# A change to a kernel

A Trainium2 kernel in raw Bass. Each change is traced through the code before it is run; then its result is given, and at the end why.

## The inputs

From the reference program:

~~~python
D_MODEL = 1024
BATCH = 1
SEQ = 1024
DEPTH = 1
DEC_BATCH = 8
DEC_SEQ = 8
PAST_LEN = 256
PAGE_SIZE = 128
MIX = D_MODEL
HEAD_DIM = 64
NSA_WIDTH = D_MODEL // 2
NSA_HEADS = NSA_WIDTH // HEAD_DIM
NSA_KV_HEADS = 2
NSA_GROUP = NSA_HEADS // NSA_KV_HEADS
NSA_BLOCK = 64
NSA_TOPK = 16
WINDOW = 512
N_NSA_KV = 6
DN_WIDTH = D_MODEL // 4
DN_HEADS = DN_WIDTH // HEAD_DIM
DN_DK = HEAD_DIM
DN_DV = HEAD_DIM
DN_CONV_W = 4
DN_CHUNK = 64
DN_CONV_DIM = 3 * DN_WIDTH
S5_WIDTH = D_MODEL - NSA_WIDTH - DN_WIDTH
S5_GROUP_CH = 16
S5_GROUPS = S5_WIDTH // S5_GROUP_CH
S5_STATE = 64
D_FF = 4 * D_MODEL
Q_BLOCK = 128
NORM_EPS = 1e-6
BIG = 1e9
NEG_INF = -1e30
SPLIT_WIDTHS = (NSA_WIDTH, N_NSA_KV * NSA_KV_HEADS * HEAD_DIM, NSA_HEADS * 3,
                3 * DN_WIDTH, DN_HEADS, DN_HEADS, DN_WIDTH, S5_WIDTH)
IN_WIDTH = sum(SPLIT_WIDTHS)
kernel_name = 'hymba_nsa_gdn_s5_decode_step'
~~~

## The kernel

This version passes the check below. Parts that the changes do not touch are left out, as marked.

~~~python
from contextlib import ExitStack
import numpy as np
import concourse.bass as bass
from concourse import mybir
P = 128
F32 = mybir.dt.float32
F32R = mybir.dt.float32r
I32 = mybir.dt.int32
ALU = mybir.AluOpType
ACT = mybir.ActivationFunctionType
AX = mybir.AxisListType
D = 1024
KT = D // P
# ... lines 14 to 26 left out
KV = 768
KCMP, VCMP, KSEL, VSEL, KWIN, VWIN = (c * P for c in range(6))
SMALL = 24 + 8 + 256
TOKEN_CHUNKS = 4
# ... lines 31 to 35 left out
FG = 256
# ... lines 37 to 104 left out
        self.eng, self.sem, self.n = eng, sem, 0
# ... lines 106 to 109 left out
class Memory:
    pass
def two_names(nc, stack, name, shape, **place):
    with nc.sbuf_tensor(f"{name}_raw", shape, F32, **place) as raw:
        pass
    return raw, stack.enter_context(nc.sbuf_tensor(f"{name}_lo", shape, F32R, **place))
def norm_transpose(nc, m, name, gain, outT, source, load):
    with ExitStack() as ctx:
        sb = lambda n, s: ctx.enter_context(nc.sbuf_tensor(f"{name}_{n}", s, F32))
        sem = m.sem
# ... lines 120 to 122 left out
        whole = sb("whole", [P, 2, KT, P])
        junk = sb("junk", [P, D])
        stat = sb("stat", [P, 4, TILES])
        gainT = sb("gain", [P, KT])
# ... lines 127 to 130 left out
        vec, hi_made, lo_made = sem(f"{name}_vec"), sem(f"{name}_hi_made"), sem(f"{name}_lo_made")
# ... lines 132 to 134 left out
        with nc.Block() as block:
# ... lines 136 to 151 left out
            def _(act):
# ... lines 153 to 159 left out
                def split(t):
                    n = ROWS[t]
                    act.wait_ge(evacuated, 2 * (t + 1))
                    act.activation(hiT[:, :, t * P:t * P + n], whole[:, t % 2, :, :n], ACT.Copy).then_inc(hi_made, 1)
                square(0)
                for t in range(TILES):
# ... lines 166 to 170 left out
                    if t >= 2:
                        split(t - 2)
                split(TILES - 2)
                split(TILES - 1)
            @block.vector
            def _(dve):
                link = Link(dve, vec)
                def subtract(t):
                    n = ROWS[t]
                    dve.wait_ge(hi_made, t + 1)
                    dve.tensor_tensor(loT[:, :, t * P:t * P + n], whole[:, t % 2, :, :n], hiT[:, :, t * P:t * P + n],
                                      ALU.subtract).then_inc(lo_made, 1)
                def evacuate(t):
                    dve.wait_ge(turned, t + 1)
                    if t >= 2:
                        dve.wait_ge(lo_made, t - 1)
# ... lines 187 to 192 left out
                for t in range(TILES):
# ... lines 194 to 203 left out
                    if t >= 3:
                        subtract(t - 3)
                    if t:
                        evacuate(t - 1)
                subtract(TILES - 3)
                evacuate(TILES - 1)
                subtract(TILES - 2)
                subtract(TILES - 1)
            @block.tensor
            def _(pe):
                for t in range(TILES):
# ... lines 215 to 217 left out
                    for k in range(KT):
# ... lines 219 to 222 left out
class InputNorm:
    def __init__(self, nc, m, stack, slots, xn, junk, gain):
        self.m, self.slots, self.xn, self.junk, self.gain = m, slots, xn, junk, gain
        sem = lambda n: m.sem(f"ln1_{n}")
        self.stat = stack.enter_context(nc.sbuf_tensor("ln1_stat", [P, 4, TILES], F32))
        self.gainT = stack.enter_context(nc.sbuf_tensor("ln1_gainT", [P, KT], F32))
# ... lines 229 to 231 left out
        self.normed, self.turned, self.hi_made, self.lo_made = sem("normed"), sem("turned"), sem("hi_made"), sem("lo_made")
# ... lines 233 to 252 left out
    def scalar(self, act, round_weights):
# ... lines 254 to 257 left out
        for t in range(TILES + 2):
# ... lines 259 to 263 left out
            if t >= 2:
                h = t - 2
                act.wait_ge(self.turned, h + 1)
                act.activation(m.hT2[0][:, :, h * P:h * P + ROWS[h]], self.banks(h), ACT.Copy).then_inc(self.hi_made, 1)
            if t == 3:
                round_weights(0)
    def vector(self, dve, rest_of_weights):
        link = Link(dve, self.vec)
        stat = self.stat
        def low(t):
            cols = slice(t * P, t * P + ROWS[t])
            dve.wait_ge(self.hi_made, t + 1)
            dve.tensor_tensor(self.m.hT2[1][:, :, cols], self.banks(t), self.m.hT2[0][:, :, cols], ALU.subtract).then_inc(self.lo_made, 1)
        def variance(t):
            n = ROWS[t]
            dve.wait_ge(self.squared, t + 1)
            dve.tensor_scalar(stat[:n, 1, t:t + 1], stat[:n, 0, t:t + 1], 1.0 / D, EPS, ALU.mult, ALU.add).then_inc(self.var_ready, 1)
        variance(0)
        for t in range(TILES):
            n = ROWS[t]
            if t + 1 < TILES:
                variance(t + 1)
            dve.wait_ge(self.std_ready, t + 1)
            link(dve.reciprocal(stat[:n, 3, t:t + 1], stat[:n, 2, t:t + 1]))
            if t == 0:
                dve.wait_ge(self.gain_made, 1)
            if t >= 2:
                dve.wait_ge(self.turned, t - 1)
            dve.scalar_tensor_tensor(self.xn[:n, t % 2, :], self.slots[t][:n], stat[:n, 3, t:t + 1], self.gain[:n],
                                     ALU.mult, ALU.mult).then_inc(self.normed, 1)
            if t >= 2:
                low(t - 2)
            if t == 4:
                rest_of_weights(0)
        low(TILES - 2)
        low(TILES - 1)
    def spread_gain(self, pe):
        m = self.m
        pe.wait_ge(self.gain_loaded, 16)
        for k in range(KT):
            last = pe.matmul(m.ps[:, 4 + k // 4, (k % 4) * P:(k % 4) * P + P], self.gainT[:, k:k + 1].to_broadcast([P, P]),
                             m.ident[:], start=True, stop=True)
        last.then_inc(self.gain_spread, 1)
    def turn(self, pe, t):
        n = ROWS[t]
        pe.wait_ge(self.normed, t + 1)
        if t >= 2:
            pe.wait_ge(self.lo_made, t - 1)
        for k in range(KT):
            last = pe.transpose(self.m.ps[:, 2 * (t % 2) + k // 4, (k % 4) * P:(k % 4) * P + n],
                                self.xn[:n, t % 2, k * P:(k + 1) * P], self.m.ident[:n, :n])
        last.then_inc(self.turned, 1)
    def wait_for(self, pe, tiles):
        pe.wait_ge(self.lo_made, tiles)
def triple(pe, out, lhs, rhs, first, last):
    pe.matmul(out, lhs[0], rhs[0], start=first, stop=False)
    pe.matmul(out, lhs[0], rhs[1], start=False, stop=False)
    return pe.matmul(out, lhs[1], rhs[0], start=False, stop=last)
# ... lines 322 to 328 stand in the diff
        NC, W, BANKS = len(chunks), KT * max(widths), len(banks)
        if preload is None:
            preload = ctx.enter_context(nc.sbuf_tensor(f"{name}_raw", [P, W], F32)), sem("w_loaded")
            loads = range(NC)
# ... lines 333 to 339 stand in the diff
        begins = [0] + ends[:-1]
        def out_by(u):
            if out_by_act:
                return 0, u + 1
            return (1, u + 1) if out_by_dve else (u % 2, u // 2 + 1)
        def slot(t, c):
            return t[:, c % 2, :KT * widths[c]].rearrange("p (k n) -> p k n", k=KT)
        if opening:
            opening()
        with nc.Block() as block:
            @block.sync
# ... lines 351 to 358 stand in the diff
            def _(pool):
                side.get("gpsimd", no_steps)(pool, evac)
            @block.scalar
            def _(act):
                def round_weights(c):
                    act.wait_ge(w_loaded, 16 * (c + 1))
                    if c >= 2:
# ... lines 366 to 372 stand in the diff
                        round_weights(begins.index(u) + 1)
                    if out_by(u)[0] == 0:
                        act.wait_ge(product, u + 1)
                        evacuation(act, True, u).then_inc(evac[0], 1)
                    side.get("scalar", no_steps)(act, u)
                side.get("stores", no_steps)(act, evac)
# ... lines 379 to 388 stand in the diff
                        rest_of_weights(begins.index(u) + 1)
                    if out_by(u)[0]:
                        dve.wait_ge(product, u + 1)
                        evacuation(dve, False, u).then_inc(evac[1], 1)
                    side.get("vector", no_steps)(dve, u)
            @block.tensor
            def _(pe):
# ... lines 396 to 406 stand in the diff
                        if feature:
                            o, width = GROUPS_N[n]
                            last = triple(pe, bank[:, :width], wk, [x[:, k, o:o + width] for x in m.hT2],
                                          k == 0, k == KT - 1)
                        else:
                            last = triple(pe, bank[:, :widths[c]],
                                          [x[:, k, n * P:(n + 1) * P] for x in m.hT2], wk, k == 0, k == KT - 1)
                    last.then_inc(product, 1)
                    side.get("tensor", no_steps)(pe, u)
TOKEN_ORDER = (3, 0, 1, 2)
def token_projection(nc, m, tokens):
    stored = m.sem("proj_stored")
    units = [(i, t) for i in range(TOKEN_CHUNKS) for t in range(TILES)]
    width = (KV + SMALL) // TOKEN_CHUNKS
    banks = range(7)
    def evacuation(eng, scalar, u):
        i, t = units[u]
        rows, c = ROWS[t], TOKEN_ORDER[i]
        src, dst = m.ps[:rows, banks[u % 7], :width], tokens[:rows, t, width * c:width * (c + 1)]
        return eng.activation(dst, src, ACT.Copy) if scalar else eng.tensor_copy(dst, src)
    def stores(sp, evac):
        def units_done(u):
            sp.wait_ge(evac[0], u // 2 + 1)
            sp.wait_ge(evac[1], (u + 1) // 2)
        sp.dma_start(m.win_sample[:, 0:PAST, :], m.cache_win).then_inc(stored, 16)
        for t0 in (0, 4):
            units_done(2 * TILES + t0 + 3)
            sp.dma_start(m.kv_prompt[t0 * P:(t0 + 4) * P, :].rearrange("(t p) n -> p t n", p=P), m.kv[:, t0:t0 + 4, 0:512]).then_inc(stored, 16)
        units_done(3 * TILES - 1)
        sp.dma_start(m.kv_sample, m.kv[:NB * NQ, TS, 0:512]).then_inc(stored, 16)
        units_done(3 * TILES + TS - 1)
        sp.dma_start(m.win_prompt.rearrange("(t p) n -> p t n", p=P), m.kv[:, TS // 2:TS, 512:768]).then_inc(stored, 16)
        units_done(len(units) - 1)
        for b in range(NB):
            sp.dma_start(m.win_sample[b, PAST:PAST + NQ, :], m.kv[b * NQ:(b + 1) * NQ, TS, 512:768]).then_inc(stored, 16)
# ... lines 442 to 448 stand in the diff
        convw = ctx.enter_context(nc.sbuf_tensor("convw", [P, 6, 4], F32))
        two_heads = ctx.enter_context(nc.sbuf_tensor("two_heads", [P, 32], F32))
        conv = m.mixT[:, 0:6, :]
# ... lines 452 to 457 stand in the diff
        def evacuation(eng, scalar, u):
            c, n = units[u]
            o, w = GROUPS_N[n]
            for g in range(G):
                half, scale = slice(64 * g, 64 * g + 64), 0.125 * 2.0 ** (4 * g + c + 1)
                src, dst = m.ps[half, u % 8, :w], m.qT[half, c, o:o + w]
                if scalar:
                    last = eng.activation(dst, src, ACT.Copy, scale=scale)
                else:
                    last = eng.tensor_scalar(dst, src, scale, None, ALU.mult)
            return last
        def load(pool, _):
            pool.dma_start(convw[:], m.conv_w).then_inc(loaded, 16)
            at, w = CONST_AT["two_heads"]
            pool.dma_start(two_heads[:], m.const[:, at:at + w]).then_inc(norm_table, 16)
            pool.memset(m.minus_half[:], -0.5)
            pool.memset(m.qk_norm[:], 1.0).then_inc(norm_filled, 1)
        def load_next(sp, _):
            sp.dma_start(m.token_raw[0], m.w_in[FEAT + TOKEN_ORDER[0]]).then_inc(m.token_raw[1], 16)
            sp.wait_ge(m.sem("proj_stored"), 16 * 2)
        def take_sums(dve):
            dve.wait_ge(sums_turned, 1)
            dve.wait_ge(norm_filled, 1)
            for t0, t1, n in ((0, TS, P), (TS, TILES, NB * NQ)):
                if t0 == 0:
                    src = m.ps[:, 4:6, :].rearrange("p a (t f y) -> p (a t) f y", t=4, f=4)
                else:
                    src = m.ps[:n, 6:7, 0:P].rearrange("p t (f y) -> p t f y", f=4)
                dst = m.qk_norm[:n, t0:t1, :].rearrange("p t (f x) -> p t f x", f=4)
                dve.tensor_scalar(dst[:, :, 0:2], src[:, :, 0:2, 0:2], 1e-6, 64.0, ALU.add, ALU.mult).then_inc(sums_made, 1)
                dve.tensor_scalar(dst[:, :, 2:4], src[:, :, 2:4, 0:2], 1e-6, None, ALU.add).then_inc(sums_made, 1)
        def tensor(pe, u):
            if u == 8:
                pe.wait_ge(norm_table, 16)
                pe.wait_ge(squared, 8)
                pe.wait_ge(qp_evac[0], 4)
                pe.wait_ge(qp_evac[1], 3)
                for g, (o, w) in enumerate(GROUPS_N):
                    for f in range(4):
                        last = pe.matmul(m.ps[32 * f:32 * f + 32, 4 + g, :w], two_heads[:], squares[:, f, o:o + w], start=True, stop=True)
                    last.then_inc(summed, 1)
            if u == 10:
                pe.wait_ge(sums_kept, 3)
                for t in range(TILES):
# ... lines 502 to 507 stand in the diff
                return
            f = u // 3 * 2 + u % 3
            if f == 0:
                dve.wait_ge(loaded, 16)
            for j in range(4):
                src, w = m.dnx[:, f, j:j + CONVN], convw[:, f, j:j + 1]
                if j == 0:
                    dve.tensor_scalar(conv[:, f, :CONVN], src, w, None, ALU.mult).then_inc(tap, 1)
                else:
                    last = dve.scalar_tensor_tensor(conv[:, f, :CONVN], src, w, conv[:, f, :CONVN], ALU.mult, ALU.add)
                    last.then_inc(conv_made if j == 3 else tap, 1)
                if j < 3:
                    dve.wait_ge(tap, 3 * f + j + 1)
        def silu(act, f):
            act.wait_ge(conv_made, f + 1)
            act.activation(conv[:, f, :SEQ], conv[:, f, :SEQ], ACT.Silu).then_inc(silu_made, 1)
            act.activation(m.convs[:, f].rearrange("p (b q) -> p b q", b=NB),
                           conv[:, f, 3 + SEQ:].rearrange("p (b s) -> p b s", b=NB)[:, :, :NQ],
                           ACT.Silu).then_inc(silu_made, 1)
        def scalar(act, u):
            if u % 3 == 2 and u // 3 * 2 < 6:
                silu(act, u // 3 * 2)
                silu(act, u // 3 * 2 + 1)
            if u in (6, 7):
                act.wait_ge(silu_made, 8)
                for f in (2 * (u - 6), 2 * (u - 6) + 1):
                    act.activation(squares[:, f, :SEQ], conv[:, f, :SEQ], ACT.Square).then_inc(squared, 1)
                    act.activation(squares[:, f, SEQ:], m.convs[:, f], ACT.Square).then_inc(squared, 1)
            if u == 8:
                act.wait_ge(conv_made, 5)
# ... lines 538 to 543 stand in the diff
    with ExitStack() as ctx:
        conv_in, conv_put, conv_kept = m.sem("conv_in"), m.sem("conv_put"), m.sem("conv_kept")
        conv_stored = m.sem("proj_stored")
        units = [(c, n) for c in range(8) for n in range(3)]
        banks = [5, 6, 7]
        evac = [m.sem("fp_evac_act"), m.sem("fp_evac_dve")]
        s5 = S5(nc, m, ctx, evac)
        flat, dnx = m.mixT[:].rearrange("p k n -> p (k n)"), m.dnx[:].rearrange("p f n -> p (f n)")
        slots = [dnx[:, t * D:(t + 1) * D] for t in range(6)] + [flat[:, t * D:(t + 1) * D] for t in (4, 5, 6)]
        norm = InputNorm(nc, m, ctx, slots, flat[:, 2 * D:4 * D].rearrange("p (a n) -> p a n", a=2), flat[:, 7 * D:8 * D],
                         s5.cs[:].rearrange("p r m n -> p (r m n)")[:, :D])
        def turn(pe, u):
            for t in ((0, 1, 2, 3, 4, 5), (6, 7, 8))[u] if u < 2 else ():
                norm.turn(pe, t)
            if u < 3:
                norm.wait_for(pe, 3 * u + 3)
        def evacuation(eng, scalar, u):
            c, n = units[u]
            o, w = GROUPS_N[n]
            src = m.ps[:, banks[u % 3], :w]
            if c < 2:
                dst = s5.uT[:, c, :, o // 8:(o + w) // 8]
                src = src.rearrange("p (b t) -> p t b", t=8)
            elif n < 2:
                dst = m.dnx[:, c - 2, 3 + o:3 + o + w]
            else:
                dst, part = m.dnx[:, c - 2, 3 + o:3 + SEQ], src[:, :SEQ - o]
                if scalar:
                    eng.activation(dst, part, ACT.Copy)
                else:
                    eng.tensor_copy(dst, part)
                dst = m.dnx[:, c - 2, 3 + SEQ:].rearrange("p (b s) -> p b s", b=NB)[:, :, 3:]
                src = src[:, SEQ - o:].rearrange("p (b s) -> p b s", b=NB)
            return eng.activation(dst, src, ACT.Copy) if scalar else eng.tensor_copy(dst, src)
        def stores(sp, evac):
            s5.store(sp)
            sp.wait_ge(evac[0], len(units) - 2)
            sp.dma_start(m.query_raw[0][:], m.w_in[0]).then_inc(m.query_raw[1], 16)
            sp.wait_ge(conv_kept, 12)
            sp.dma_start(m.conv_prompt, m.conv_last[:]).then_inc(conv_stored, 16)
            sp.dma_start(m.conv_sample, m.convbuf[:]).then_inc(conv_stored, 16)
            sp.wait_ge(s5.stored, 32)
        def gpsimd(pool, _):
            norm.pad(pool)
            pool.dma_start(m.convbuf[:], m.state_conv).then_inc(conv_in, 16)
            s5.load(pool)
            pool.wait_ge(norm.normed, 6)
# ... lines 591 to 597 left out
            for f in range(6):
                pool.wait_ge(evac[0], 3 * (f + 2) + 3)
# ... lines 600 to 602 left out
        project(nc, m, "fp", m.w_in[10:FEAT] + m.w_in[4:10], [P] * 8, units, evacuation, True, banks,
                {"sync": stores, "gpsimd": gpsimd, "scalar": s5.scalar, "vector": s5.vector, "tensor": s5.tensor, "sync_first": lambda sp, _: norm.load(sp),
                 "scalar_before": norm.scalar, "vector_before": norm.vector,
                 "tensor_first": lambda pe, _: norm.spread_gain(pe), "tensor_before": turn}, evac, m.feat_raw, out_by_act=True)
STORES_OF_INPUT = 2 + 1 + 1 + NB + 1 + 2
class S5:
    M, T, NBLK = 8, 8, SEQ // 8
    COLS = TOK // 8
    HEAD = 512 - 3 * COLS
# ... lines 612 to 615 left out
    def __init__(self, nc, m, stack, u_out):
        self.m, self.u_out = m, u_out
        M, N = self.M, self.NBLK
        sb = lambda n, s: stack.enter_context(nc.sbuf_tensor(f"s5_{n}", s, F32))
# ... lines 620 to 643 left out
        sem = lambda n: m.sem(f"s5_{n}")
# ... lines 645 to 670 left out
    def power(self, ri, lo, hi):
        return self.ak[:, ri, lo - 1:hi - 1, :].unsqueeze(3).to_broadcast([P, hi - lo, self.M, 32])
# ... lines 673 to 738 left out
    def angles(self, dve):
# ... lines 740 to 747 left out
        link(dve.tensor_scalar(v[:, K], v[:, K], 12582912.0, None, ALU.subtract))
# ... lines 749 to 760 left out
    def powers(self, dve):
# ... lines 762 to 768 left out
        while n < self.T:
# ... lines 770 to 774 left out
            tt(ak[:, 0, n:2 * n, :], ak[:, 0, n:2 * n, :], at[:, 0, :n, :], ALU.subtract)
# ... lines 776 to 781 left out
    def input_matrix(self, dve):
# ... lines 783 to 786 left out
        link(dve.tensor_scalar(AR, ar, 1.0, None, ALU.subtract))
# ... lines 788 to 797 left out
        link(tt(T0, T0, T1, ALU.subtract))
# ... lines 799 to 801 left out
        for ri, (x, y, op) in enumerate(((0, 1, ALU.subtract), (1, 0, ALU.add))):
# ... lines 803 to 806 left out
    def input_powers(self, dve):
# ... lines 808 to 810 left out
        for ri, op in ((0, ALU.subtract), (1, ALU.add)):
# ... lines 812 to 817 left out
    def output_powers(self, dve):
# ... lines 819 to 821 left out
        for ri, op in ((0, ALU.add), (1, ALU.subtract)):
# ... lines 823 to 828 left out
    def phases(self, dve):
# ... lines 830 to 833 left out
        while n < N:
# ... lines 835 to 839 left out
            tt(cs[:, 0, :, n:2 * n], cs[:, 0, :, n:2 * n], ta[:, :, :n], ALU.subtract)
# ... lines 841 to 846 left out
    def sums_at(self, ri, ct, blocks):
        ps, lo, hi = self.m.ps, blocks.start, blocks.stop
        c = 2 * ri + ct
        if c < 3:
            return [(ps[:, 0:4, c * self.COLS + lo:c * self.COLS + hi], lo, hi)]
        tail = ps[:, 4, 0:4 * self.REST].rearrange("p (m n) -> p m n", m=4)
        parts = [(ps[:, 0:4, 3 * self.COLS + lo:3 * self.COLS + min(hi, self.HEAD)], lo, self.HEAD)] if lo < self.HEAD else []
        start = max(lo, self.HEAD)
        return parts + [(tail[:, :, start - self.HEAD:hi - self.HEAD], start, hi)]
    def sample_decay(self, dve):
        tt, link, st, M = dve.tensor_tensor, self.link, self.st, self.M
        a8 = lambda ri: self.ak[:, ri, self.T - 1, :].unsqueeze(2).to_broadcast([P, M, NB])
        for ri, op in ((0, ALU.subtract), (1, ALU.add)):
# ... lines 860 to 862 left out
    def block_sums(self, dve):
# ... lines 864 to 867 left out
        for dst, ri, phase in ((z[:, 0], 0, cs[:, 0]), (tmp[:, 0], 1, cs[:, 1]), (z[:, 1], 1, cs[:, 0]), (tmp[:, 1], 0, cs[:, 1])):
            for ct in range(2):
                for src, lo, hi in self.sums_at(ri, ct, prompt):
                    tt(dst[:, 4 * ct:4 * ct + 4, lo:hi], src, phase[:, 4 * ct:4 * ct + 4, lo:hi], ALU.mult)
# ... lines 872 to 878 left out
        link(tt(z[:, 1], z[:, 1], tmp[:, 1], ALU.subtract))
# ... lines 880 to 884 left out
    def states(self, dve):
# ... lines 886 to 893 left out
        tt(h[:, 0], h[:, 0], tmp[:, 0], ALU.subtract)
# ... lines 895 to 903 left out
    def tensor(self, pe, u):
# ... lines 905 to 921 left out
        if u == 12:
            pe.wait_ge(self.ca_made, 1)
            pe.wait_ge(self.g_read, 1)
            for ct in range(2):
                for lo, hi in ((0, 1), (1, T)):
                    for ri in range(2):
                        for q in range(4):
                            mm = 4 * ct + q
                            rhs = self.ca[:, ri, lo - 1:hi - 1, mm, :] if lo else self.cw[:, ri, mm, :]
                            last = pe.matmul(m.ps[32 * q:32 * q + 32, 4, (ct * T + lo) * 32:(ct * T + hi) * 32], self.bb[:, ri, mm, :], rhs,
# ... lines 932 to 977 left out
class DeltaGates:
    GG, BETA, GC, GL, NGC, EGC, EGL, EDEC, T0, T1 = range(10)
    TABLES = ("upto", "upto_s", "ones_s", "seq_row")
    def __init__(self, nc, m, stack):
        H = 4
        sb = lambda n, s: stack.enter_context(nc.sbuf_tensor(f"dg_{n}", s, F32))
# ... lines 984 to 991 left out
        sem = lambda n: m.sem(f"dg_{n}")
        self.evac = [sem("evac_act"), sem("evac_dve")]
# ... lines 994 to 1018 left out
    def scalar(self, act, u):
        m, gate = self.m, self.gate
        if u == 10:
            act.wait_ge(self.evac[0], 5)
            act.wait_ge(self.evac[1], 4)
# ... lines 1024 to 1038 left out
    def vector(self, dve, u):
# ... lines 1040 to 1045 left out
        if u == 10:
            dve.wait_ge(self.loaded, 16 * self.LOADS)
            dve.wait_ge(self.evac[0], 5)
            dve.wait_ge(self.evac[1], 4)
# ... lines 1050 to 1065 left out
        if u == 17:
# ... lines 1067 to 1071 left out
            dve.tensor_tensor(gate[:, T0], gate[:, self.GL], gate[:, self.GC], ALU.subtract).then_inc(self.sums_out, 1)
# ... lines 1073 to 1086 left out
class SampleAttention:
# ... lines 1088 to 1093 left out
    def __init__(self, nc, m, stack):
        self.m = m
        ck, mix = m.ck, m.mixT
        hold = lambda n, s: stack.enter_context(nc.sbuf_tensor(f"sa_{n}", s, F32))
# ... lines 1098 to 1109 left out
        sem = lambda n: m.sem(f"sa_{n}")
# ... lines 1111 to 1356 left out
def delta_net(nc, m):
    with ExitStack() as ctx:
        sb = lambda n, s: ctx.enter_context(nc.sbuf_tensor(f"dn_{n}", s, F32))
        sem = lambda n: m.sem(f"dn_{n}")
        H, DG = 4, m.dg
# ... lines 1362 to 1396 left out
        sa = SampleAttention(nc, m, ctx)
        sa.place_tables(AT[:, 1:3].rearrange("p j h n -> p (j h n)"))
        pages = ctx.enter_context(nc.sbuf_tensor("pages", [1, NB * PAGES], I32))
# ... lines 1400 to 1425 left out
        def at_step(p, s, level, pieces):
            if s < STEPS[p]:
                level(p, s)
            for piece, j in pieces:
                if j is not None:
# ... lines 1431 to 1444 left out
        with nc.Block() as block:
# ... lines 1446 to 1484 left out
            def _(pool):
# ... lines 1486 to 1534 left out
                for p in range(1, len(PAIRS)):
                    a, b = following(p)
                    if a is not None:
# ... lines 1538 to 1690 left out
            def _(dve):
# ... lines 1692 to 1752 left out
                def level(p, s):
                    n, c = rows_in(PAIRS[p][0]), len(PAIRS[p])
                    if s == 0:
# ... lines 1756 to 1761 left out
                        dve.tensor_tensor(flat(T[:n, 1, :c]), eye, flat(B[:n, 0, :c]), ALU.subtract)
                        dve.wait_ge(bt, step_no(p, 0))
                        dve.tensor_tensor(flat(T[:n, 0, :c]), eye, m.ps[:n, L0, :c * 128].rearrange("p (a n) -> p a n", n=32),
                                          ALU.subtract).then_inc(t_ready, 1)
# ... lines 1766 to 1768 left out
                    if s < SMALL_LEVELS:
                        dve.tensor_tensor(T[:n, :, :c], T[:n, :, :c], bank[:n, :, :c], ALU.subtract).then_inc(t_ready, 1)
# ... lines 1771 to 1852 left out
                for p in range(1, len(PAIRS)):
# ... lines 1854 to 1858 left out
                    if a is not None:
# ... lines 1860 to 1906 left out
            def _(pe):
# ... lines 1908 to 2153 left out
                for p in range(2, len(PAIRS)):
                    (a, b), (c, d) = following(p), chained(p)
                    for s, (first, then) in enumerate((([(w_products, c)], [(rows_of, a)]),
# ... lines 2157 to 2161 left out
                        at_step(p, s, lower, first)
                        if not first and s:
# ... lines 2164 to 2167 left out
                        elif s:
                            keep_busy(L0, 1 if then and a is not None else 4)
                        if s == 0 and a is not None:
# ... lines 2171 to 2209 left out
def prompt_attention(nc, m):
    with ExitStack() as ctx:
        sb = lambda n, s: ctx.enter_context(nc.sbuf_tensor(f"pa_{n}", s, F32))
        sem = lambda n: m.sem(f"pa_{n}")
# ... lines 2214 to 2218 left out
        old = m.dg.gate[:].rearrange("p c t h -> p (c t h)")
# ... lines 2220 to 2222 left out
        PTN, TURNS = 6, 3
# ... lines 2224 to 2236 left out
        def slot(e, g):
            return 2 * (e % 4) + g
# ... lines 2239 to 2282 left out
        def schedule(e):
# ... lines 2284 to 2286 left out
            parts = max((k + 1) // 2, (n + TURNS - 1) // TURNS)
            return [(range(min(k, 2 * j), min(k, 2 * j + 2)), range(n * j // parts, n * (j + 1) // parts)) for j in range(parts)]
        ROUNDS = range(len(UNITS) + LAG)
        first_hi = sem("first_hi")
# ... lines 2291 to 2294 left out
        with nc.Block() as block:
# ... lines 2296 to 2300 left out
            def _(pe):
# ... lines 2302 to 2329 left out
                def turn(e, k):
# ... lines 2331 to 2336 left out
                    for s, (col, _) in enumerate(groups(e)[k]):
                        for g in range(G):
                            last = pe.transpose(m.ps[:, 4 + st % TURNS, (2 * s + g) * P:(2 * s + g + 1) * P],
                                                probs[:, slot(e, g), col:col + P], m.ident[:])
# ... lines 2341 to 2389 left out
            def _(dve):
                link = Link(dve, vec)
                def rows(e, j):
# ... lines 2393 to 2396 left out
                    for g in range(G):
                        c, x = score_at(e, j, g), slot(e, g)
# ... lines 2399 to 2404 left out
                def factors(e):
                    i, r = UNITS[e]
                    x = slice(slot(e, 0), slot(e, 0) + 2)
# ... lines 2408 to 2412 left out
                def scale(e):
                    x, (o, w) = slot(e, 0), branches(UNITS[e][0])[0]
# ... lines 2415 to 2434 left out
                def cmp_shift(b):
# ... lines 2436 to 2448 left out
                    link(dve.tensor_tensor(part, part, mx.unsqueeze(2).to_broadcast([P, n * 8, 16]), ALU.subtract))
                    dve.tensor_tensor(cmp_p[:, t0:t1], cmp_p[:, t0:t1], slopes.unsqueeze(1).unsqueeze(3).to_broadcast([P, n, 8, 16]),
                                      ALU.mult).then_inc(cmp_shifted, 1)
                def rest_of_first(p):
                    dve.wait_ge(first_hi, p + 1)
                    raw, lo = (first_part(t[:, 0, :], p) for t in (m.w_raw, m.w_lo))
                    last = dve.tensor_tensor(lo, raw, first_part(m.w_first, p), ALU.subtract)
# ... lines 2456 to 2490 left out
            def _(pool):
                for e, (i, r) in enumerate(UNITS):
                    pool.wait_ge(fac_ready, e + 1)
                    for g, b in ((1, 0), (1, 1), (0, 1)):
                        x, (o, w) = slot(e, g), branches(i)[b]
# ... lines 2496 to 2498 left out
            def _(act):
                def exps(e, b):
# ... lines 2501 to 2503 left out
                    for g in range(G):
                        x = slot(e, g)
# ... lines 2506 to 2520 left out
                def round_first(p):
# ... lines 2522 to 2524 left out
                    act.activation(first_part(m.w_first, p), first_part(m.w_raw[:, 0, :], p), ACT.Copy).then_inc(first_hi, 1)
# ... lines 2526 to 2549 left out
def project_and_mlp(nc, m):
    with ExitStack() as ctx:
        sb = lambda n, s, dt=F32: ctx.enter_context(nc.sbuf_tensor(f"mlp_{n}", s, dt))
        sem = lambda n: m.sem(f"mlp_{n}")
        NG = FF // FG
        WN = KT * FG
        OC = D // OUT_CHUNKS
        HALF = 512
        FAST = 7 * (NG - 1)
        hi_of = sb("mix_hi", [P, KT, PADT], F32R)
# ... lines 2560 to 2564 left out
        with ExitStack() as first:
            early = lambda n, s, dt=F32: first.enter_context(nc.sbuf_tensor(f"mlp_{n}", s, dt))
# ... lines 2567 to 2570 left out
        a_sum, a_lo = two_names(nc, ctx, "mlp_a", [P, 3, HALF])
        a_hi = sb("a_hi", [P, 3, HALF], F32R)
        samp_sum = sb("samp_sum", [P, NB * NQ])
        stat, fin, gainT = sb("stat", [P, 4, TILES]), sb("fin", [P, 4, TILES]), sb("gainT", [P, KT])
# ... lines 2575 to 2577 left out
        up_raw, up_lo, up_hi = (t.rearrange("p (k n) -> p k n", k=KT) for t in (w_raw[:, 1, :], w_lo[:, 1, :], w_hi[1]))
# ... lines 2579 to 2603 left out
        SIGN = {"+": ALU.add, "-": ALU.subtract}
# ... lines 2605 to 2677 left out
        with nc.Block() as block:
# ... lines 2679 to 2721 left out
            def _(act):
                def round_weights(q):
# ... lines 2724 to 2783 left out
                round_weights(1)
                act.wait_ge(gain_spread, 1)
                act.activation(gain[:], m.ps[:, 4:6, :].rearrange("p a n -> p (a n)"), ACT.Copy).then_inc(gain_made, 1)
                for q in (2, 3, 4):
                    round_weights(q)
# ... lines 2789 to 2879 left out
            def _(dve):
                link = Link(dve, vec)
                halves = [0]
                def rest_of_weights(q):
                    dve.wait_ge(w_hi_made, q)
                    s = q % WSLOTS
                    dve.tensor_tensor(w_lo[:, s, :], w_raw[:, s, :], w_hi[s], ALU.subtract).then_inc(w_lo_made, 1)
                def rest_of_mix(t):
                    dve.wait_ge(mix_hi, t + 1)
                    dst = lo_of[:, :, cols(t)] if t < TS else hi_of[:, :, TOK:PADT]
                    dve.tensor_tensor(dst, m.mixT[:, :, cols(t)], hi_of[:, :, cols(t)], ALU.subtract).then_inc(mix_lo, 1)
# ... lines 2891 to 2918 left out
                def low(t):
                    dve.wait_ge(h2_hi, t + 1)
                    dve.tensor_tensor(lo_of[:, :, cols(t)], ln2_banks(t), hi_of[:, :, cols(t)], ALU.subtract).then_inc(h2_lo, 1)
                def correct_corner():
                    for t in range(4):
                        dve.tensor_tensor(corner((1, 1), t), corner((1, 1), t), corner((1, 0), t), ALU.add).then_inc(folded, 1)
                    for t in range(4):
                        dve.wait_ge(folded, t + 1)
                        dve.tensor_tensor(corner((1, 1), t), corner((1, 1), t), corner((0, 1), t), ALU.subtract).then_inc(folded, 1)
                def rest_of_up(g, f):
                    dve.wait_ge(up_hi_made, 2 * (g - 1) + f + 1)
                    dve.tensor_tensor(up_half(up_lo, f), up_half(up_raw, f), up_half(up_hi, f), ALU.subtract).then_inc(up_lo_made, 1)
                def rest_of_left(n):
                    hi, lo, total = a_slot(n)
                    source = total if len(left(n)) > 1 else hid_block(n, left(n)[0])
                    dve.wait_ge(a_hi_made, n + 1)
                    dve.tensor_tensor(lo, source, hi, ALU.subtract).then_inc(a_lo_made, 1)
                def rest_of_right(n):
                    hi, lo, total = b_slot(n)
                    source = total if len(right(n)) > 1 else down_block(n, right(n)[0])
                    dve.wait_ge(b_hi_made, n + 1)
                    dve.tensor_tensor(lo, source, hi, ALU.subtract).then_inc(b_lo_made, 1)
# ... lines 2941 to 2944 left out
                def rest_of_sample(g):
                    dve.wait_ge(samp_hi_made, 2 * g + 2)
                    dve.tensor_tensor(samp[:, 0:2, NB * NQ:], hid[:, g % 2, :, SEQ:TOK], samp[:, 0:2, :NB * NQ], ALU.subtract)
                    dve.tensor_tensor(samp[:, 2, NB * NQ:], samp_sum[:], samp[:, 2, :NB * NQ], ALU.subtract).then_inc(samp_lo_made, 1)
# ... lines 2949 to 3000 left out
                for u in range(OPS - TILES):
# ... lines 3002 to 3004 left out
                    if u == 5:
                        rest_of_weights(1)
                    if u in (TILES + 1, 2 * TILES + 1, 2 * TILES + 4):
                        rest_of_weights({TILES + 1: 2, 2 * TILES + 1: 3, 2 * TILES + 4: 4}[u])
# ... lines 3009 to 3079 left out
            def _(pe):
                def spread_gain():
                    pe.wait_ge(gain_loaded, 16)
                    for k in range(KT):
# ... lines 3084 to 3086 left out
                def turn(t):
# ... lines 3088 to 3091 left out
                    for k in range(KT):
# ... lines 3093 to 3095 left out
                for u, (kind, g, x, y) in enumerate(units):
                    bank = m.ps[:, bank_of(u), :]
                    if kind == "op":
# ... lines 3099 to 3105 left out
                        whi, wlo = (w.rearrange("p (k n) -> p k n", k=KT) for w in (w_hi[s], w_lo[:, s, :]))
                        for k in range(KT):
                            if t < TS:
                                last = triple(pe, bank[:, :OC], (hi_of[:, k, cols(t)], lo_of[:, k, cols(t)]),
                                              (whi[:, k, :], wlo[:, k, :]), k == 0, k == KT - 1)
                            else:
                                pe.matmul(bank[:, :OC], hi_of[:, k, SEQ:PADT], whi[:, k, :], start=k == 0, stop=False)
                                last = pe.matmul(bank[:, :OC], hi_of[:, k, SEQ:PADT], wlo[:, k, :], start=False, stop=k == KT - 1)
# ... lines 3114 to 3124 left out
                    if kind == "up":
# ... lines 3126 to 3133 left out
                        whi, wlo = up_half(up_hi, f), up_half(up_lo, f)
                        for k in range(KT):
                            last = triple(pe, bank[:, :w], (whi[:, k, :], wlo[:, k, :]),
                                          (hi_of[:, k, o:o + w], lo_of[:, k, o:o + w]), k == 0, k == KT - 1)
# ... lines 3138 to 3156 left out
                    else:
                        first = FAST if y else FAST + 2
                        pairs = [(FAST + 2 * g, first), (FAST + 2 * g + 1, first + 1)]
# ... lines 3160 to 3163 left out
                                      e == 0, e == len(pairs) - 1)
                    last.then_inc(product, 1)
def hymba_layer(nc, a, o):
    m = Memory()
    with ExitStack() as ctx:
        live = []
        stored = {n: nc.alloc_semaphore(n) for n in ("proj_stored", "dn_stored", "s5_stored", "fin_stored", "caches_loaded", "prompt_tables")}
        def sem(name):
            if name in stored:
                return stored[name]
            live.append(nc.alloc_semaphore(name))
            return live[-1]
        def recycle_semaphores():
            nc.clear_and_free_semaphores(live)
            live.clear()
            nc.all_engine_barrier()
        def release(sems):
            nc.clear_and_free_semaphores(sems)
            for x in sems:
                live.remove(x)
        m.sem = sem
        keep = lambda n, s: ctx.enter_context(nc.sbuf_tensor(n, s, F32))
        m.ps = ctx.enter_context(nc.psum_tensor("ps", [P, 8, 512], F32))
        m.const = a["const"]
        m.x_prompt, m.x_sample = a["x_prompt"], a["x_sample"]
        m.w_in = [a["w_feat"][c] for c in range(FEAT)] + [a["w_token"][c] for c in range(TOKEN_CHUNKS)]
        m.cache_win, m.state_conv, m.state_dn = a["cache_win"], a["state_conv"], a["state_dn"]
        m.conv_w, m.a_log, m.dt_bias, m.norm_w = a["conv_w"], a["a_log"], a["dt_bias"], a["norm_w"]
        m.kv_prompt, m.kv_sample, m.win_prompt, m.win_sample = o["kv_p"], o["kv_s"], o["win_p"], o["win_s"]
        m.conv_prompt, m.conv_sample = o["conv_p"], o["conv_s"]
        m.dn_prompt, m.dn_sample = o["dn_p"], o["dn_s"]
        m.a, m.o = a, o
        m.ident = keep("ident", [P, P])
        ident_loaded = m.sem("ident_loaded")
        with nc.Block() as block:
            @block.sync
            def _(sp):
                at, w = CONST_AT["ident"]
                sp.dma_start(m.ident[:], m.const[:, at:at + w]).then_inc(ident_loaded, 16)
                sp.wait_ge(ident_loaded, 16)
        right = lambda stack, n, s, dt=F32: stack.enter_context(nc.sbuf_tensor(n, s, dt, side="right"))
        with ExitStack() as mixed:
            m.mixT, m.mix_lo = two_names(nc, mixed, "mixT", [P, KT, PADC])
            mixers = mixed.enter_context(ExitStack())
            hold = lambda n, s: mixers.enter_context(nc.sbuf_tensor(n, s, F32))
            with ExitStack() as normed:
# ... lines 3210 to 3215 stand in the diff
                    m.dnx = right(features, "dnx", [P, 6, PADC])
                    kept = list(live)
                    feature_and_s5(nc, m)
                    used = [x for x in live if x not in kept]
                    m.release_features = lambda: release(used)
                    m.qT = hold("qT", [P, 4, TOK])
                    m.convs = hold("convs", [P, 6, NB * NQ])
                    m.qk_norm, m.minus_half = hold("qk_norm", [P, TILES, 8]), hold("minus_half", [P, TILES * 8])
                    token_raw = m.uT[:].rearrange("p c n -> p (c n)")[:, :KT * (KV + SMALL) // TOKEN_CHUNKS]
                    m.token_raw = token_raw, m.sem("token_raw_loaded")
                    query_projection(nc, m)
                tokens = hold("tokens", [P, TILES, KV + SMALL])
                m.kv, m.small = tokens[:, :, :KV], tokens[:, :, KV:]
                gates = mixers.enter_context(ExitStack())
                m.dg = DeltaGates(nc, m, gates)
                token_projection(nc, m, tokens)
            with ExitStack() as caches:
                m.ck = right(caches, "ck", [P, NB * PAGES, 512])
                with nc.sbuf_tensor("before_w_first", [P, 104], F32):
                    with nc.sbuf_tensor("w_first", [P, KT * FG], F32R) as m.w_first:
                        pass
                m.kselT, m.kwinT = hold("kselT", [P, TOK]), hold("kwinT", [P, TOK])
                m.kcT, m.vc = hold("kcT", [P, 16]), hold("vc", [16, P])
                m.prompt_early = hold("prompt_early", [P, 1808])
                at = [0, 1024, 1664, 1792, 1800, 1808]
                sel, win, cmp, own, slope = (m.prompt_early[:, a:b] for a, b in zip(at, at[1:]))
                m.prompt_tables = [("dist_sel", sel), ("dist_win", win), ("dist_cmp", cmp), ("rep16", m.dg.C["upto"]),
                                   ("own_head", own), ("slopes", slope)]
                delta_net(nc, m)
                recycle_semaphores()
            m.w_raw, m.w_lo = two_names(nc, ctx, "w", [P, WSLOTS, KT * FG], side="right")
            m.w_loaded = [m.sem(f"w_loaded{s}") for s in range(WSLOTS)]
            m.w_lo_made = m.sem("w_lo_made")
            prompt_attention(nc, m)
            mixers.close()
            m.x2 = right(ctx, "x2", [P, TILES, D])
            project_and_mlp(nc, m)
        nc.clear_and_free_semaphores(live)
def host_inputs(i):
    f = np.float32
    w = i["w_in"][0]
    kt = lambda x: np.ascontiguousarray(x.reshape(KT, P, -1).transpose(1, 0, 2).reshape(P, -1))
    feat = [np.concatenate([w[:, h * HD:(h + 1) * HD], w[:, (h + 4) * HD:(h + 5) * HD]], 1) for h in range(4)]
    feat += [w[:, 1304 + c * P:1304 + (c + 1) * P] for c in range(6)]
    feat += [w[:, 2336 + c * P:2336 + (c + 1) * P] for c in range(2)]
    a = {
        "const": constants_array(),
        "x_prompt": i["x_prompt"][0], "x_sample": i["x_sample"].reshape(NB * NQ, D),
        "ln1": i["ln1"][0].reshape(KT, P).T,
        "w_feat": np.stack([kt(x) for x in feat]),
        "w_token": np.stack([kt(x) for x in np.split(np.concatenate([w[:, 512:1304], w[:, 2072:2336]], 1), TOKEN_CHUNKS, 1)]),
# ... lines 3267 to 3296 left out
    a["ln2"] = i["ln2"][0].reshape(KT, P).T
# ... lines 3298 to 3300 left out
    a["w_out"] = np.stack([kt(x) for x in np.split(np.concatenate([heads, wo[512:]], 0), OUT_CHUNKS, 1)])
    a["w_up"] = i["mlp_up"][0].reshape(KT, P, FF // FG, FG).transpose(2, 1, 0, 3)
# ... lines 3303 to 3308 left out
def host_outputs(r):
# ... lines 3310 to 3313 left out
    return (r["y_p"].reshape(1, SEQ, D), r["y_s"].reshape(NB, NQ, D),
            r["kv_p"].reshape(1, 1, SEQ, 4, 2, HD), r["kv_s"].reshape(1, NB, NQ, 4, 2, HD),
            r["win_p"].reshape(1, 1, 512, 2, 2, HD), r["win_s"].reshape(1, NB, PAST + NQ, 2, 2, HD),
            r["conv_p"].transpose(2, 1, 0).reshape(1, 1, 3, KV), r["conv_s"].transpose(2, 3, 1, 0).reshape(1, NB, 3, KV),
# ... lines 3318 to 3332 left out
~~~

## The check

Each version is built for the chip and then run in the instruction-level simulator with its race detector on. The run must end, and the outputs must be finite and agree with the reference within bounds. A version can fail by a data race, a semaphore race, a deadlock, NaN or inf, wrong values, a read of memory that it has not written, or a refusal by the build. The simulator fills memory that was never written with NaN and refuses most reads of bytes that still belong to an earlier tile. The race detector takes semaphore waits and drains, with what follows from them, as order. Queue order serves between TensorE's matmuls and transposes, except in the row-tile case below; on another engine it does not order a compute instruction's write after an earlier compute instruction's read, whatever the distance. It also counts as data races, when nothing orders them, two engines on one PSUM bank and 32-partition quadrant, reads included; two matmuls from different row tiles of one tiling mode into one bank and quadrant; and two Pool instructions in which different Q7 cores both read or both write the same 16 partitions, the cores being counted from each operand's start partition. A wait on an engine's compute instruction covers its earlier compute instructions. Most reads of SBUF or PSUM bytes last written under another tensor's name are refused, padding included.

## Change 1, to the kernel above

~~~diff
--- before.py
+++ after.py
@@ -322,7 +322,7 @@
 def no_steps(*_):
     pass
 def project(nc, m, name, chunks, widths, units, evacuation, feature, banks=range(8), side=None, evac=None,
-            preload=None, out_by_dve=False, out_by_act=False, opening=None):
+            preload=None, out_by_dve=False, out_by_act=False, opening=None, ready=None):
     side = side or {}
     with ExitStack() as ctx:
         sem = lambda n: m.sem(f"{name}_{n}")
@@ -333,7 +333,9 @@
         else:
             loads = range(1, NC)
         raw, w_loaded = preload
-        hi, lo = (ctx.enter_context(nc.sbuf_tensor(f"{name}_{n}", [P, 2, W], F32R)) for n in ("whi", "wlo"))
+        parts = ctx.enter_context(nc.sbuf_tensor(f"{name}_w", [P, 2, 2, W], F32R))
+        hi, lo = parts[:, :, 0, :], parts[:, :, 1, :]
+        split = 0 if ready is None else 1
         hi_made, lo_made, product = (sem(n) for n in ("hi_made", "lo_made", "product"))
         evac = evac or [sem("evac_act"), sem("evac_dve")]
         ends = [max(u for u, unit in enumerate(units) if unit[0] == c) + 1 for c in range(NC)]
@@ -351,8 +353,8 @@
             def _(sp):
                 side.get("sync_first", no_steps)(sp, evac)
                 for c in loads:
-                    if c:
-                        sp.wait_ge(lo_made, c)
+                    if c > split:
+                        sp.wait_ge(lo_made, c - split)
                     sp.dma_start(raw[:, :KT * widths[c]], chunks[c]).then_inc(w_loaded, 16)
                 side.get("sync", no_steps)(sp, evac)
             @block.gpsimd
@@ -366,7 +368,8 @@
                         act.wait_ge(product, ends[c - 2])
                     n = KT * widths[c]
                     act.activation(hi[:, c % 2, :n], raw[:, :n], ACT.Copy).then_inc(hi_made, 1)
-                side.get("scalar_before", lambda _, first: first(0))(act, round_weights)
+                if not split:
+                    side.get("scalar_before", lambda _, first: first(0))(act, round_weights)
                 side.get("scalar_first", no_steps)(act, evac)
                 for u in range(len(units)):
                     if u in begins and begins.index(u) + 1 < NC:
@@ -379,10 +382,11 @@
             @block.vector
             def _(dve):
                 def rest_of_weights(c):
-                    dve.wait_ge(hi_made, c + 1)
+                    dve.wait_ge(hi_made, c + 1 - split)
                     n = KT * widths[c]
                     dve.tensor_tensor(lo[:, c % 2, :n], raw[:, :n], hi[:, c % 2, :n], ALU.subtract).then_inc(lo_made, 1)
-                side.get("vector_before", lambda _, first: first(0))(dve, rest_of_weights)
+                if not split:
+                    side.get("vector_before", lambda _, first: first(0))(dve, rest_of_weights)
                 side.get("vector_first", no_steps)(dve, evac)
                 for u in range(len(units)):
                     if u in begins and begins.index(u) + 1 < NC:
@@ -396,11 +400,14 @@
                 side.get("tensor_first", no_steps)(pe, evac)
                 for u, (c, n) in enumerate(units):
                     side.get("tensor_before", no_steps)(pe, u)
-                    if u in begins:
-                        pe.wait_ge(lo_made, c + 1)
+                    if u in begins and c >= split:
+                        pe.wait_ge(lo_made, c + 1 - split)
                     if u >= BANKS:
                         pe.wait_ge(evac[out_by(u - BANKS)[0]], out_by(u - BANKS)[1])
-                    w = (slot(hi, c), slot(lo, c))
+                    if c < split:
+                        w = [ready[:, x, :].rearrange("p (k n) -> p k n", k=KT) for x in range(2)]
+                    else:
+                        w = (slot(hi, c), slot(lo, c))
                     bank = m.ps[:, banks[u % BANKS], :]
                     for k in range(KT):
                         wk = [x[:, k, :] for x in w]
@@ -442,7 +449,7 @@
     dg = m.dg
     project(nc, m, "kvp", [m.w_in[FEAT + c] for c in TOKEN_ORDER], [width] * TOKEN_CHUNKS, units, evacuation, False, banks,
             {"sync": stores, "gpsimd": lambda pool, _: dg.gpsimd(pool), "scalar": dg.scalar, "vector": dg.vector, "tensor": dg.tensor},
-            dg.evac, m.token_raw)
+            dg.evac, m.token_raw, ready=m.token_first)
 def query_projection(nc, m):
     with ExitStack() as ctx:
         units = [(c, n) for c in range(4) for n in range(3)]
@@ -452,6 +459,8 @@
         squared, summed, sums_kept, sums_turned, sums_made, norm_table, norm_filled = (
             m.sem(f"qk_{n}") for n in ("squared", "summed", "sums_kept", "sums_turned", "sums_made", "norm_table", "norm_filled"))
         m.qk_sums_made = sums_made
+        first_hi, first_lo = m.sem("token_first_hi"), m.sem("token_first_lo")
+        m.token_first_made = first_lo
         squares, sums = m.dnx[:, 0:4, 0:TOK], m.dnx[:, 4, 0:TOK]
         qp_evac = [m.sem("qp_evac_act"), m.sem("qp_evac_dve")]
         loaded, tap, conv_made, silu_made = (m.sem(f"conv_{n}") for n in ("loaded", "tap", "made", "silu"))
@@ -502,6 +511,9 @@
                     last = pe.transpose(m.ps[:ROWS[t], 4 + t // 4, (t % 4) * P:(t % 4 + 1) * P], sums[:, t * P:t * P + ROWS[t]], m.ident[:])
                 last.then_inc(sums_turned, 1)
         def vector(dve, u):
+            if u == 9:
+                dve.wait_ge(first_hi, 1)
+                dve.tensor_tensor(m.token_first[:, 1, :], m.token_raw[0], m.token_first[:, 0, :], ALU.subtract).then_inc(first_lo, 1)
             if u == 11:
                 take_sums(dve)
             if u % 3 == 2 or u // 3 * 2 >= 6:
@@ -538,6 +550,8 @@
                 for g, (o, w) in enumerate(GROUPS_N):
                     act.wait_ge(summed, g + 1)
                     act.activation(sums[:, o:o + w], m.ps[:, 4 + g, :w], ACT.Copy).then_inc(sums_kept, 1)
+                act.wait_ge(m.token_raw[1], 16)
+                act.activation(m.token_first[:, 0, :], m.token_raw[0], ACT.Copy).then_inc(first_hi, 1)
         project(nc, m, "qp", m.w_in[:4], [P] * 4, units, evacuation, True,
                 side={"gpsimd": load, "sync": load_next, "vector": vector, "scalar": scalar, "tensor": tensor}, evac=qp_evac, preload=m.query_raw, opening=m.release_features)
 def feature_and_s5(nc, m):
@@ -3210,6 +3224,9 @@
                 m.hT2 = [right(normed, n, [P, KT, PADT], F32R) for n in ("h_hi", "h_lo")]
                 m.uT = right(normed, "uT", [P, 2, TOK])
                 m.convbuf, m.conv_last = right(normed, "convbuf", [P, 6, NB, 3]), right(normed, "conv_last", [P, 6, 3])
+                with nc.sbuf_tensor("before_token_first", [P, (112192 - 52704) // 4], F32):
+                    with nc.sbuf_tensor("token_first", [P, 2, KT * (KV + SMALL) // TOKEN_CHUNKS], F32R) as m.token_first:
+                        pass
                 with ExitStack() as features:
                     raw = right(features, "feat_raw", [P, KT * P])
                     m.feat_raw, m.query_raw = (raw, m.sem("feat_raw_loaded")), (raw, m.sem("query_raw_loaded"))
~~~

### Trace

1. Hunks in order.
 - `project` gains `ready=None`.
 - `whi`/`wlo` become one tensor `parts` `[P, 2, 2, W]` with views `hi` and `lo`; `split` is 0 or 1.
 - SP's raw-load wait shifts by `split`.
 - ACT and DVE skip rounding chunk 0 when `split` is 1; DVE's `hi_made` count shifts.
 - PE's `lo_made` wait shifts, and chunk 0 reads `ready`.
 - `token_projection` passes `ready=m.token_first`.
 - `query_projection` makes semaphores `first_hi` and `first_lo`. DVE at u=9 writes `token_first[:, 1]`; ACT at u=8 writes `token_first[:, 0]`, both from `token_raw`.
 - `hymba_layer` fixes an address for `token_first` `[P, 2, 2112]` F32R and frees it at once.

2. Layout of `parts`. For kvp, W = 8·264 = 2112, so one half is 8448 B, one slot (hi then lo) 16896 B, and `parts` 33792 B, the same as the two former tensors. `hi[:, c % 2, :n]` and `slot(hi, c)` index the view as they indexed the tensor; the last dimension stays contiguous and the partition is dim 0. For qp and fp, W = 1024 and the total is 16384 B, also unchanged. `ready[:, x, :]` splits 2112 into k=8, n=264, which matches `widths[0]`. Shapes close.

3. Where is `token_first`? The left stack holds `ident` (512 B) and `mixT`. `conv[:, f, 3 + SEQ:]` split over 8 samples with 3+8 columns gives PADC = 1115, so `mixT` is 35680 B. The constant 52704 then leaves 16512 B below `ident`, which is the 16 KiB scratch plus 128 B. The filler is 59488 B, so `token_first` is 112192..129088: hi up to 120640, lo above. 

4. Does query projection use those bytes on the left? `qT` 17408 B ends at 70112, `convs` 1536 at 71648, the two 288 B tensors at 72224, `convw` 96 and `two_heads` 128 at 72448, qp's `parts` 16384 at 88832. Nothing on the left reaches 112192.

5. On the right, from a top of 229376: `hT2` is 2·36864 (PADT = 1152, from `hi_of[:, :, TOK:PADT]` taking 64 columns), `uT` 8704, `convbuf` 576, `conv_last` 72, `feat_raw` 4096, `dnx` 26760. `dnx` starts near 115400, so `token_first` overlaps it. Each row f is 4460 B: f=0 from about 115400, f=3 from about 128780, f=4 from about 133240. The overlap covers f=0..2 and the first bytes of f=3; `sums` in f=4 is clear.

6. Are those rows dead when ACT writes hi at u=8? Readers are the DVE taps (f=0..3 at u=0, 1, 3, 4) and PE's `squares` matmuls. ACT has passed `act.wait_ge(conv_made, 5)`, which covers taps of f=0..4, including columns 1088..1114. The loop before the new lines ends with `act.wait_ge(summed, 3)`; PE's last matmul carries that increment, so all reads of `squares` are over. ACT's own `squares` writes are ordered through `squared` 8, PE and `summed`. This closes for hi.

7. DVE writes lo over f=1..3 at u=9. Queue order does not cover its own earlier tap reads, but `dve.wait_ge(first_hi, 1)` follows ACT's `conv_made` 5 and `summed` 3, so taps and PE reads are both ordered. It also makes hi visible to the subtract. ACT's Copy has an F32R output from F32 SBUF; DVE reads F32 and F32R and writes F32R, the operand kinds of `rest_of_weights`. Legal and ordered.

8. Is `token_raw` filled by then, and can the wait hang? SP issues qp chunks 1..3 with `lo_made` 1..3, then `load_next` sends the token DMA with +16. `begins` is [0,3,6,9]; DVE's `rest_of_weights(2)` at u=3 gives `lo_made` 3, so the DMA goes out without needing ACT's u=8. ACT waits `m.token_raw[1]` at 16, the full count. PE at u=8 needs `squared` 8, `qp_evac[0]` 4 (u=6) and `qp_evac[1]` 3 (u=5), all earlier. PE at u=9 needs `lo_made` 4, made by DVE at u=6. DVE waits at u=9 only on ACT's u=8; ACT's u=10 does not precede it. PE's u=10 transposes need `sums_kept` 3, incremented before the new ACT lines. No cycle. After the new lines DVE meets `u // 3 * 2 >= 6` and returns, so nothing follows by accident.

9. Between the blocks, who orders PE's chunk-0 read after `first_lo`? `m.token_first_made` is not waited on in the printed lines. The passing code loads `ident` in a block where only SP waits and later engines read it unguarded, so a block's end orders all engines under the detector. The same covers SP's unguarded load of chunk 1 over `token_raw`, whose chunk-0 reads by ACT and DVE precede the block end.

10. Who writes 112192..129088 before PE reads it? `tokens` is 38016 B from 72224, ending at 110240. Then come the gates: `gate` with 10·9·4 floats is 1440 B, `upto` at 128 columns would be 512 B, ending at exactly 112192. The allocation lines of `DeltaGates` are left out, so that sum is not proved. A bound helps: the right stack without `feat_raw` and `dnx` starts near 146280, and kvp's 33792 B must fit, so its base is at most about 112490. The slot layout of step 2 makes slot 0 coincide with `token_first` at base 112192, which agrees. No printed line contradicts it.

11. kvp by hand, `split` = 1, units 9 per chunk. SP: c=1 no wait; c=2 `lo_made` 1; c=3 `lo_made` 2. ACT at u=0: `round_weights(1)` waits 32 on `w_loaded` (16 left from query plus 16) and writes slot 1. At u=9 c=2 waits `product` 9 and writes slot 0, over `token_first`, after PE's nine chunk-0 units. At u=18 c=3 waits 18. DVE waits `hi_made` c = 1, 2, 3; lo of c=2 follows `product` 9 through `hi_made` 2. PE waits `lo_made` 1, 2, 3 at u=9, 18, 27. Raw reuse: `lo_made` k means both readers of the raw chunk are done. Every count matches its increments.

12. Names: PE reads chunk 0 as `token_first`, last written as `token_first`; from c=2 the bytes are written and read as `kvp_w`. The earlier `dnx` and s5 bytes are never read after the overlay. Values are the same chunk `TOKEN_ORDER[0]`, split the same way.

13. Semaphores: `first_hi` and `first_lo` are created after `used` was captured, so `release_features` does not clear them; both stay in `live` until `recycle_semaphores`. The total cannot be formed, and grows by two.

14. Weighing: no fault is found. The riskiest access is `token_first` over `dnx` while query projection runs, closed by `act.wait_ge(summed, g + 1)` with `conv_made` 5. The residual doubt is the unseen gate size. The forecast is a pass.

Verdict before the run: it passes the check (chance of passing: 83 in 100).

### Result

The version passed the check. It also gave the right result on a Trainium2 chip.

## Why change 1 passed

A near version read memory that it had not written, or went out of bounds:

~~~text
RuntimeError: Attempt to read data for sbuf tensor kvp_w (id: 49) accessed memory that's potentially conflicting with
  - token_first (line 3224, 
~~~

From that version to this one:

~~~diff
--- before.py
+++ after.py
@@ -323,5 +323,5 @@
     pass
 def project(nc, m, name, chunks, widths, units, evacuation, feature, banks=range(8), side=None, evac=None,
-            preload=None, out_by_dve=False, out_by_act=False, opening=None, split=0):
+            preload=None, out_by_dve=False, out_by_act=False, opening=None, ready=None):
     side = side or {}
     with ExitStack() as ctx:
@@ -336,4 +336,5 @@
         parts = ctx.enter_context(nc.sbuf_tensor(f"{name}_w", [P, 2, 2, W], F32R))
         hi, lo = parts[:, :, 0, :], parts[:, :, 1, :]
+        split = 0 if ready is None else 1
         hi_made, lo_made, product = (sem(n) for n in ("hi_made", "lo_made", "product"))
         evac = evac or [sem("evac_act"), sem("evac_dve")]
@@ -404,5 +405,8 @@
                     if u >= BANKS:
                         pe.wait_ge(evac[out_by(u - BANKS)[0]], out_by(u - BANKS)[1])
-                    w = (slot(hi, c), slot(lo, c))
+                    if c < split:
+                        w = [ready[:, x, :].rearrange("p (k n) -> p k n", k=KT) for x in range(2)]
+                    else:
+                        w = (slot(hi, c), slot(lo, c))
                     bank = m.ps[:, banks[u % BANKS], :]
                     for k in range(KT):
@@ -446,5 +450,5 @@
     project(nc, m, "kvp", [m.w_in[FEAT + c] for c in TOKEN_ORDER], [width] * TOKEN_CHUNKS, units, evacuation, False, banks,
             {"sync": stores, "gpsimd": lambda pool, _: dg.gpsimd(pool), "scalar": dg.scalar, "vector": dg.vector, "tensor": dg.tensor},
-            dg.evac, m.token_raw, split=1)
+            dg.evac, m.token_raw, ready=m.token_first)
 def query_projection(nc, m):
     with ExitStack() as ctx:
~~~

The tightest place is the change of name. Query projection writes the rounded weights as `token_first`; kvp's `parts` tensor (`kvp_w`) overlaps those bytes. The check refuses most reads of bytes last written under another tensor's name, a matmul's here among them, so PE must read chunk 0 through `ready[:, x, :]`, chosen by `if c < split`. Chunk 2 then writes slot 0 as `kvp_w`, after `act.wait_ge(product, ends[c - 2])`, that is `product` 9.

The near version kept `w = (slot(hi, c), slot(lo, c))` for every chunk. With `split=1` nothing in kvp rounds chunk 0, so PE read slot 0 under `kvp_w`, and the run reports `kvp_w` "potentially conflicting with" `token_first`. The message proves the overlap, not equal bases. The deciding rule is the checker's, stated in the check and shown by this message. What the near version would compute on a chip is not run.

The other risk is writing `token_first` over `dnx`, which is still allocated. ACT writes the high part after `act.wait_ge(conv_made, 5)` and the last `act.wait_ge(summed, g + 1)`. DVE follows through `dve.wait_ge(first_hi, 1)`, so the taps and PE's `squares` reads of the covered rows are finished.

The trace in hindsight. Step 12 decides the naming: chunk 0 is read as `token_first`, later chunks as `kvp_w`. Steps 6 and 7 close the overlay on `dnx`.

Step 8 is false in "DVE waits at u=9 only on ACT's u=8": `out_by(9)` gives DVE unit 9, so it first waits `product` 10 from PE's u=9. PE's u=9 needs `lo_made` 4 and the bank's old evacuation, not DVE's u=9, so there is still no cycle.

Step 9 inferred block-end ordering from how `ident` is loaded; the pass agrees. Step 10 rested on left-out `DeltaGates` lines: the near message confirms an overlap, while base 112192 stays unproved. The pass settles the doubt over space and over two more semaphores.

To carry over. When a weight part is prepared early in bytes that a later tensor will overlap, check that each read uses the name of the last write, and that the early write waits for every reader of the bytes it covers.
